# A change to a kernel

A Trainium2 kernel in Tile. Each change is traced through the code before it is run; then its result is given, and at the end why.

## The inputs

From the reference program:

~~~python
D_MODEL = 1024
BATCH = 1
SEQ = 512
DEPTH = 1
N_MIXERS = 4
QBLOCK = 128
NORM_EPS = 1e-6
NEG_BIG = -1e30
F32 = jnp.float32
DA_HEADS = 8
DA_HEAD_DIM = 64
DA_IN_WIDTH = 3 * DA_HEADS * 2 * DA_HEAD_DIM
NSA_HEADS = 16
NSA_KV_GROUPS = 2
NSA_HEAD_DIM = 64
NSA_QBLOCK = 64
CMP_BLOCK = 32
CMP_STRIDE = 16
CMP_HIDDEN = 256
SEL_BLOCK = 64
N_SELECT = 8
WINDOW = 512
NSA_IN_WIDTH = NSA_HEADS * NSA_HEAD_DIM + 6 * NSA_KV_GROUPS * NSA_HEAD_DIM + 3 * NSA_HEADS
GDN_HEADS = 8
GDN_HEAD_DIM = 128
GDN_CHUNK = 64
GDN_IN_WIDTH = 4 * GDN_HEADS * GDN_HEAD_DIM + 2 * GDN_HEADS
CONV_WIDTH = 4
LRU_WIDTH = D_MODEL
LRU_BLOCKS = 4
LRU_C = 8.0
N_GROUPS = 4
EXPERTS_PER_GROUP = 4
N_EXPERTS = N_GROUPS * EXPERTS_PER_GROUP
TOP_K_IN_GROUP = 2
D_EXPERT = 512
CTX_LEN = 256
GRID_W = 64
F_WIDTH = D_MODEL // 2
F_GROUPS = 4
F_GROUP_DIM = F_WIDTH // F_GROUPS
HEAD_DIM = 64
NA_WIDTH = D_MODEL - F_WIDTH
NA_HEADS = NA_WIDTH // HEAD_DIM
MIX_WIDTH = F_WIDTH + NA_WIDTH
WIN_ROWS_MAX = 8
def setup_inputs(seed=0):
    out = dict(first_inputs(seed))
    for name, value in second_inputs(seed + 1).items():
        if name != "x":
            out[name + "_2"] = value
    return out
def setup_inputs(seed=0):
    import zlib
    import numpy as np
    out = dict(_drawn_inputs(seed))
    spreads = {}
    factors = {'norm_ffn': 2.993,
     'da_q_norm': 4.668,
     'da_k_norm': 3.983,
     'da_lambda_q1': 2.874,
     'da_lambda_k2': 7.724,
     'da_subln': 3.412,
     'moe_b_group': 4.564,
     'moe_b_router': 8.0,
     'ctx_2': 2.855,
     'norm_g_2': 7.559,
     'b_ada_2': 3.702,
     'q_norm_g_2': 8.0,
     'k_norm_g_2': 8.0,
     'rel_bias_2': 40.174}
    for name, (base, spread) in spreads.items():
        noise = np.random.default_rng([zlib.crc32(name.encode()), seed]).standard_normal(out[name].shape)
        drawn = base * np.exp(spread * noise) if base else spread * noise
        out[name] = jnp.asarray(drawn.astype(out[name].dtype))
    for name, factor in factors.items():
        out[name] = (out[name] * factor).astype(out[name].dtype)
    return out
~~~

## The kernel

This version passes the check below. Parts that the changes do not touch are left out, as marked.

~~~python
import math
from contextlib import ExitStack
import numpy as np
import concourse.bass as bass
import concourse.tile as tile
from concourse import mybir
from concourse._compat import with_exitstack
F16 = mybir.dt.float16
F32 = mybir.dt.float32
I32 = mybir.dt.int32
AF = mybir.ActivationFunctionType
ALU = mybir.AluOpType
AX = mybir.AxisListType
PSUM = bass.MemoryType.PSUM
DRAM = bass.MemoryType.DRAM
P = 128
T = 512
D = 1024
NT = 4
KD = 8
EPS = 1e-6
NEG = -1e30
SW = 256.0
NE = 16
CAP = 96
NHALF = 257
def _table(items):
    t, n = {}, 0
    for name, w in items:
        t[name] = (n, n + w)
        n += w
    return t, n
COLS, NSMALL = _table((("qg", 1), ("kg", 1), ("subln", 1), ("g2", 8), ("cx", 8), ("cc", 8),
                       ("bada", 24), ("lam", 256), ("rb", 20), ("wr", 160), ("gffn", 8)))
CC, NCST = _table((("ident", 128), ("tri", 128), ("iota", CAP), ("lt4", 16), ("rc", 20), ("e96", NE), ("sel", 2),
                   ("hs", 8), ("gqs", 8), ("gks", 8)))
MASTER0 = 256.0
def _consts():
    c = np.zeros((P, NCST), np.float32)
    def put(name, a):
        c[:, CC[name][0]:CC[name][1]] = np.broadcast_to(np.asarray(a, np.float32), (P, CC[name][1] - CC[name][0]))
# ... lines 42 to 57 left out
    put("rc", np.concatenate([3.0 - np.arange(4), np.tile(1.0 - np.arange(4), 4)]))
# ... lines 59 to 77 left out
def _window(rel):
    q = np.arange(P)
    k = np.arange(256)
    dr = k[None, :] % 8 - q[:, None] % 8 + 7
    dc = np.clip(k[None, :] // 8 - 8 - q[:, None] // 8, -15, 15) + 15
    return rel[:, dr, dc].transpose(1, 0, 2).reshape(P, 8 * 256)
@with_exitstack
def block_kernel(ctx: ExitStack, tc: tile.TileContext, a, out, dbg=None):
    nc = tc.nc
    const = ctx.enter_context(tc.tile_pool(name="const", bufs=1))
    big = ctx.enter_context(tc.tile_pool(name="big", bufs=1))
    wk = ctx.enter_context(tc.tile_pool(name="wk", bufs=1))
    tiny = ctx.enter_context(tc.tile_pool(name="tiny", bufs=3))
    psm = ctx.enter_context(tc.tile_pool(name="psm", bufs=3, space=PSUM))
    pst = ctx.enter_context(tc.tile_pool(name="pst", bufs=2, space=PSUM))
    pss = ctx.enter_context(tc.tile_pool(name="pss", bufs=3, space=PSUM))
    dram = ctx.enter_context(tc.tile_pool(name="dram", bufs=1, space=DRAM))
    def bank(kind, name):
        return {"mm": psm, "tp": pst, "sc": pss}[kind].tile([P, 512], F32, tag=kind, name=name)
    def slot(name, dt=F32):
        t = big.tile([P, 2048], F32, tag="slot", bufs=18, name=name)
        return t if dt == F32 else t.bitcast(dt)
    class View:
        def __init__(self, parts):
            self.parts, self.n = parts, parts[0].shape[1]
        def __getitem__(self, idx):
            k = idx[1]
            if isinstance(k, slice):
                assert (k.stop - 1) // self.n == k.start // self.n
                i = k.start // self.n
                return self.parts[i][(idx[0], slice(k.start - i * self.n, k.stop - i * self.n)) + idx[2:]]
            return self.parts[k // self.n][(idx[0], k % self.n) + idx[2:]]
    def rows(name, n=NT):
        return View([slot(f"{name}{i}").rearrange("p (t d) -> p t d", t=2) for i in range(n // 2)])
    def hl_slots(name):
        ts = [slot(f"{name}{i}", F16).rearrange("p (v k t) -> p v k t", v=2, k=4) for i in range(2)]
        return ts, View([t[:, 0] for t in ts]), View([t[:, 1] for t in ts])
    def w4(name, dt=F32):
        t = wk.tile([P, D], F32, tag="w4", bufs=5, name=name)
        return t if dt == F32 else t.bitcast(dt)
    def w2(name):
        return wk.tile([P, 512], F32, tag="w2", bufs=6, name=name)
    def sqt(name):
        return wk.tile([P, 512], F32, tag="sq", bufs=2, name=name)
    def h15(name):
        return wk.tile([P, 768], F16, tag="h15", bufs=5, name=name)
    def mm(o, lhsT, rhs, start, stop):
        nc.tensor.matmul(o, lhsT=lhsT, rhs=rhs, start=start, stop=stop)
    def mm3(o, lh, ll, rh, rl, first, last):
        mm(o, lh, rh, first, False)
        mm(o, lh, rl, False, False)
        mm(o, ll, rh, False, last)
    def stt(o, in0, sc, in1, op0=ALU.mult, op1=ALU.add):
        return nc.vector.scalar_tensor_tensor(o, in0, sc, in1, op0=op0, op1=op1)
    def hilo(h, l, src, scale=1.0):
        nc.scalar.activation(h, src, AF.Copy, scale=scale)
        if isinstance(scale, float) and scale == 1.0:
            return nc.vector.tensor_tensor(l, src, h, op=ALU.subtract)
        return stt(l, src, scale, h, op1=ALU.subtract)
    x_in = rows("x_in")
    cst = const.tile([P, NCST], F32, name="cst")
    gmixB = w4("gmixB")
    sm = const.tile([P, NSMALL], F32, name="sm")
    def S(name, i=0, n=1):
        lo = COLS[name][0]
        return sm[:, lo + i:lo + i + n]
    def K(name, i=0, n=None):
        lo, hi = CC[name]
        return cst[:, lo + i:(hi if n is None else lo + i + n)]
    ident = K("ident")
    mhalf = const.tile([P, 8], F32, name="mhalf")
    nc.gpsimd.memset(mhalf, -0.5)
    def load(src, name, parts=1, q=None, between=()):
        n = 2048 // src.shape[2]
        ts = [slot(f"{name}{i}") for i in range(-(-src.shape[1] // n))]
        step = max(n // parts, 1)
        for i in range(0, src.shape[1], step):
            w = min(step, src.shape[1] - i)
            o = ts[i // n][:, i % n * src.shape[2]:(i % n + w) * src.shape[2]].rearrange("p (k n) -> p k n", k=w)
            (q or nc.sync).dma_start(o, src[:, i:i + w])
            if i // step < len(between):
                between[i // step]()
        return ts
    def cols(w, c):
        return w[:, c * 512:(c + 1) * 512].rearrange("(k p) n -> p k n", p=P)
    def rsqrt(ss, n, mult, eps, name):
        u = tiny.tile([P, n], F32, tag=f"rs{n}", name=name + "u")
        nc.vector.tensor_scalar(u, ss, mult, eps, op0=ALU.mult, op1=ALU.add)
        r = tiny.tile([P, n], F32, tag=f"rr{n}", name=name + "r")
        nc.gpsimd.tensor_tensor(r, u, mhalf[:, :n], op=ALU.pow)
        return r
    def row_squares(src, name):
        ss = tiny.tile([P, 1], F32, tag="ss", name=name + "ss")
        junk = sqt(name + "j").bitcast(F16)
        nc.scalar.activation(junk, src, AF.Square, accum_out=ss)
        return ss
    def row_rstd(src, name, scale=1.0):
        ss = row_squares(src, name)
        return rsqrt(ss, 1, 1.0 / (D * scale * scale), EPS / (scale * scale), name)
    def transpose_to(o, in_, n=P):
        nc.tensor.transpose(o, in_, ident[:n, :n])
    def flip_half(src, h, l, t, nm, scale, g):
        pt = bank("tp", f"{nm}{t}{g}")
        for k in range(4):
            transpose_to(pt[:, k * P:(k + 1) * P], src[:, (g * 4 + k) * P:(g * 4 + k + 1) * P])
        o = (slice(None), slice(g * 4, g * 4 + 4), slice(t * P, (t + 1) * P))
        hilo(h[o], l[o], pt.rearrange("p (k t) -> p k t", k=4), scale)
    def flip_rows(src, h, l, t, nm, scale):
        for g in range(2):
            flip_half(src, h, l, t, nm, scale, g)
    class Fill:
        def __init__(self, gen, total):
            self.gen, self.total, self.done, self.live = gen, total, 0, True
        def step(self, n=1):
            for _ in range(n):
                if self.live:
                    try:
                        next(self.gen)
                        self.done += 1
                    except StopIteration:
                        self.live = False
        def upto(self, frac):
            while self.live and self.done < frac * self.total:
                self.step()
        def drain(self):
            while self.live:
                self.step()
    def run_all(*gens):
        for g in gens:
            for _ in g:
                pass
    class Weights:
        def __init__(self, src, name, scale=SW, parts=1, q=None, between=(), pool=()):
            self.r = load(src, name, parts, q, between)
            self.s = []
            self.name, self.scale, self.pool, self.i = name, scale, pool, 0
            self.pieces = 2 * len(self.r)
# ... lines 215 to 230 left out
        def w(self):
            self.piece(self.pieces)
            return [View([t[:, v].rearrange("p (k n) -> p k n", n=512) for t in self.s]) for v in range(2)]
    DQ = 1.0 / (64.0 * SW)
    def heads_norm(ps, o, name, desc):
        sq = sqt(name + "sq")
        nc.scalar.activation(sq, ps, AF.Square)
        ss = tiny.tile([P, 8], F32, tag="ss8", name=name + "ss8")
        nc.vector.reduce_sum(ss, sq.rearrange("p (h d) -> p h d", d=64), axis=AX.X)
        r = rsqrt(ss, 8, 1.0 / 64, EPS / (desc * desc), name)
        return lambda: nc.vector.tensor_tensor(o.rearrange("p (h d) -> p h d", d=64), ps.rearrange("p (h d) -> p h d", d=64),
                                               r[:, :, None].to_broadcast([P, 8, 64]), op=ALU.mult)
    def pairs_T(nats, gain, th, tl, name):
        n = len(nats) * P
        for j in range(4):
            pt = bank("tp", f"{name}p{j}")
            for t, nat in enumerate(nats):
                transpose_to(pt[:, t * P:(t + 1) * P], nat[:, j * P:(j + 1) * P])
            hilo(th[:, j, :n], tl[:, j, :n], pt[:, :n], gain(j))
            yield
    def project(ah, al, t, w, name, kk=range(KD), every=KD, dense=False, then=()):
        ps = bank("sc" if dense and (t + dense) % 2 == 0 else "mm", name)
        s = slice(t * P, (t + 1) * P)
        for i, k in enumerate(kk):
            mm3(ps, ah[:, k, s], al[:, k, s], w[0][:, k, :], w[1][:, k, :], k == kk[0], k == kk[-1])
            if i % every == every - 1 and k != kk[-1]:
                yield
                while then:
                    then.pop()()
        return ps
    def turn(norm, nat, s, o, row=None):
        def go():
            norm()
            if row is not None:
                v = nat.rearrange("p (h d) -> p h d", d=64)
                nc.vector.tensor_tensor(v, v, row[:, None, :].to_broadcast([P, 8, 64]), op=ALU.mult)
            hilo(s[:, :512], s[:, 512:], nat, 64.0 if row is None else 1.0)
            nc.sync.dma_start_transpose(o, s)
        return go
# ... lines 270 to 291 left out
    def proj_plain(ah, al, n, w, evac, nm, nxt, every, late, dense=False):
        for t in range(n):
            ps = yield from project(ah, al, t, w.w, f"{nm}{t}", every=every, dense=dense)
            if t == 0 and late:
                yield from late.pop()
            evac(t, ps)
            if nxt:
                nxt.piece(-(-4 // n))
            yield
    _, hTh, hTl = hl_slots("hT")
    W = {}
    start = ExitStack()
    start.enter_context(tc.manual_schedule())
    def load_x(t):
        nc.sync.dma_start(x_in[:, t, :], a["x"][t * P:(t + 1) * P, :])
# ... lines 307 to 314 left out
    def x_scale(t):
        rs0[t] = row_rstd(x_in[:, t, :], f"n{t}")
    def x_norm(t):
        stt(x_in[:, t, :], x_in[:, t, :], rs0[t], gmixB, op1=ALU.mult)
    def x_flip(t, g):
        flip_half(x_in[:, t, :], hTh, hTl, t, "hp", 64.0, g)
    def q0_part(t, p):
        if p == 0:
            q0ps[t] = bank("sc" if t == 3 else "mm", f"q0{t}")
        w = W["q0"].s[p // 2].rearrange("p v (k n) -> p v k n", n=512)
        ts = slice(t * P, (t + 1) * P)
        for k in (2 * p, 2 * p + 1):
            mm3(q0ps[t], hTh[:, k, ts], hTl[:, k, ts], w[:, 0, k % 4, :], w[:, 1, k % 4, :], k == 0, k == KD - 1)
    def x_half(t):
        x_flip(t, 0)
        x_flip(t, 1)
# ... lines 331 to 359 left out
    lp = const.tile([P, 2], F32, name="lp")
# ... lines 361 to 364 left out
    csil = const.tile([P, KD, 32], F32, name="csil")
# ... lines 366 to 368 left out
    le = const.tile([P, 2], F32, name="le")
    nc.scalar.activation(le, lp, AF.Exp)
    lam = const.tile([P, 1], F32, name="lam")
    lt = const.tile([P, 1], F32, name="lt")
    nc.vector.tensor_sub(lt, le[:, 0:1], le[:, 1:2])
    nc.vector.tensor_scalar(lam, lt, 0.2, -1.0, op0=ALU.add, op1=ALU.mult)
    gq = const.tile([P, 8], F32, name="gq")
    gk = const.tile([P, 8], F32, name="gk")
# ... lines 377 to 380 left out
    wog = const.tile([P, 1], F32, name="wog")
    nc.vector.tensor_scalar_mul(wog, S("subln"), 0.8 * SW)
    tri = const.tile([P, P], F16, name="tri")
    nc.vector.tensor_copy(tri, K("tri"))
    ones = const.tile([P, P], F16, name="ones")
    nc.gpsimd.memset(ones, 1.0)
    misc = const.tile([P, 1152], F32, tag="misc", name="misc_a")
    master = misc[:, :512]
    nc.gpsimd.dma_start(master, a["master"])
    wrg = S("wr", 0, 160).rearrange("p (k n) -> p k n", k=KD)
    stt(wrg, wrg, 1.0 / 64.0, S("gffn", 0, 8)[:, :, None].to_broadcast([P, KD, 20]), op1=ALU.mult)
    start.close()
    vx = [slot(f"v{hf}", F16).rearrange("p (v t n) -> p v t n", v=2, t=NT) for hf in range(2)]
    QK = [None, None]
    def proj_qkv(hf, every, nxt):
# ... lines 396 to 399 left out
        yield from proj_heads(hTh, hTl, NT, W[f"q{hf}"], lambda j: gq[:, hf * 4 + j:hf * 4 + j + 1], qk[0], qk[1], DQ,
                              f"q{hf}", W[f"k{hf}"], every, late, None if hf else q0ps, not hf)
        if hf == 0:
            W["q1"] = Weights(cols(a["da_w_in"], 1), "wq1")
        yield from proj_heads(hTh, hTl, NT, W[f"k{hf}"], lambda j: gk[:, hf * 4 + j:hf * 4 + j + 1], qk[2], qk[3], DQ,
                              f"k{hf}", W[f"v{hf}"], every, late, None, 0 if hf else 2,
                              turned=QK[1][1].rearrange("p v j t -> p (v j) t") if hf else None)
        if hf == 0:
            W["k1"] = Weights(cols(a["da_w_in"], 3), "wk1")
        def evac(t, ps):
            hilo(vh[:, t, :], vl[:, t, :], ps, 1.0 / SW)
        yield from proj_plain(hTh, hTl, NT, W[f"v{hf}"], evac, f"v{hf}", nxt, every, late, not hf)
    def qkslot(hf):
        QK[hf] = [slot(f"{x}k{hf}", F16).rearrange("p (v j t) -> p v j t", v=2, j=4) for x in "qk"]
    def attention(hf, fill, last=None):
# ... lines 415 to 420 left out
        def scores(h, i):
            n = P * (i + 1)
            nm = f"{hf * 4 + h}{i}"
            pscs = [bank("sc", f"s{nm}{c}") for c in range(2)]
            for step in range(3):
                for c in range(2):
                    r = slice(c * 64, c * 64 + 64)
                    A = (qh, qh, ql)[step]
                    B = (kh, kl, kh)[step]
                    mm(pscs[c][:, :n], A[r, h, i * P:(i + 1) * P], B[r, h, :n], step == 0, step == 2)
            st[h, i] = pscs
        def soft1(h, i):
# ... lines 433 to 436 left out
            if i == 0:
                sums_h[h] = tiny.tile([P, 2, 4], F32, tag="sums", name="sums" + nm)
            sums = sums_h[h]
            pex = []
            for c, ps in enumerate(st[h, i]):
                z = w2(f"z{nm}{c}")
                mx = tiny.tile([P, 1], F32, tag="mx", name=f"mx{nm}{c}")
# ... lines 444 to 448 left out
        def soft2(h, i):
            n = P * (i + 1)
            nm = f"{hf * 4 + h}{i}"
            pex, sums = st[h, i], sums_h[h]
            rho = tiny.tile([P, 1], F32, tag="rho", name="rho" + nm)
            nc.vector.reciprocal(rho, sums[:, 1, i:i + 1])
            nc.vector.tensor_scalar(rho, rho, sums[:, 0, i:i + 1], lam, op0=ALU.mult, op1=ALU.mult)
            stt(pex[0][:, :n], pex[1][:, :n], rho, pex[0][:, :n])
            st[h, i] = pex[0]
        def flip(h, i):
            n = P * (i + 1)
            nm = f"{hf * 4 + h}{i}"
            pd = st[h, i]
            pt = bank("tp", "pt" + nm)
            for b in range(i + 1):
                transpose_to(pt[:, b * P:(b + 1) * P], pd[:, b * P:(b + 1) * P])
            pth, ptl = h15("pth" + nm), h15("ptl" + nm)
            hilo(pth[:, :n], ptl[:, :n], pt[:, :n], 256.0)
            st[h, i] = (pth, ptl)
        def values(h, i):
            if i == 0:
                pos[h] = bank("mm", f"o{hf * 4 + h}")
            pth, ptl = st.pop((h, i))
            hs = slice(h * P, (h + 1) * P)
            for b in range(i + 1):
                bs = slice(b * P, (b + 1) * P)
                mm3(pos[h][:, i * P:(i + 1) * P], pth[:, bs], ptl[:, bs], vh[:, b, hs], vl[:, b, hs], b == 0, b == i)
        def norm_o(h):
# ... lines 477 to 480 left out
            ss = tiny.tile([P, 4], F32, tag="oss", name=f"oss{head}")
            nc.vector.reduce_sum(ss, sq.rearrange("p (h d) -> p h d", d=P), axis=AX.X)
            ep = tiny.tile([P, 4], F32, tag="oep", name=f"oep{head}")
            s0 = sums_h[h][:, 0, :]
            stt(ep, s0, EPS * 128.0 * 16384.0 ** 2, s0, op1=ALU.mult)
            nc.vector.tensor_tensor(ss, ss, ep, op=ALU.add)
            r = rsqrt(ss, 4, 65536.0 / (128.0 * 16384.0 ** 2), 0.0, f"or{head}")
            pos[h] = (po, r)
        def scale_o(h):
            head = hf * 4 + h
            po, r = pos[h]
            on = w2(f"on{head}")
            nc.vector.tensor_tensor(on.rearrange("p (h d) -> p h d", d=P), po.rearrange("p (h d) -> p h d", d=P),
                                    r[:, :, None].to_broadcast([P, 4, P]), op=ALU.mult)
            pos[h] = on
        def flip_o(h):
            head = hf * 4 + h
            on = pos.pop(h)
            pt = bank("tp", f"ot{head}")
            for i in range(NT):
                transpose_to(pt[:, i * P:(i + 1) * P], on[:, i * P:(i + 1) * P])
            hilo(oTh[:, head, :].rearrange("p (c r) -> p c r", r=8), oTl[:, head, :].rearrange("p (c r) -> p c r", r=8),
                 pt.rearrange("p (r c) -> p c r", r=8))
        n = len(steps)
        for s in range(n + 4):
# ... lines 506 to 526 left out
    mod = const.tile([P, 24, 2], F32, name="mod")
    aff = const.tile([P, 2, KD], F32, name="aff")
    def modulation(n):
# ... lines 530 to 536 left out
        ar = sqt(f"ar{n}")
        nc.scalar.activation(ar, ps, AF.Copy)
        yield
        mp = bank("sc", f"modp{n}")
# ... lines 541 to 545 left out
    def modulated():
        ada = {n: modulation(n) for n in range(4)}
        order = (2, 3, 0, 1)
        for n in order[:2]:
            next(ada[n])
        for i in range(4):
            yield from ada[order[i]]
            if i + 2 < 4:
                next(ada[order[i + 2]])
            if i == 3:
                for v in range(2):
                    stt(aff[:, v, :], mod[:, 8:16, v], 1.0, S("g2", 0, 8), op0=ALU.add, op1=ALU.mult)
    qkslot(0)
    side = Fill(modulated(), 12)
# ... lines 560 to 564 left out
    def both():
        for i, _ in enumerate(proj_qkv(1, 2, None)):
            if i % 4 == 0:
                side.step()
            yield
# ... lines 570 to 572 left out
    XP = rows("XP")
    yps = {}
    def out_part(t, c, half, kk):
        if kk[0] == 0:
            yps[t, c] = bank("sc" if half and c else "mm", f"y{half}{t}{c}")
        s = slice(t * P, (t + 1) * P)
        wh, wl = ws[half].w
        for k in kk:
            mm3(yps[t, c], oTh[:, half * 4 + k, s], oTl[:, half * 4 + k, s], wh[:, 2 * k + c, :], wl[:, 2 * k + c, :], k == 0, k == 3)
    def out_add(t, c):
        cs = slice(c * 512, (c + 1) * 512)
        stt(XP[:, t, cs], yps[t, c], 1.0 / (64.0 * SW), XP[:, t, cs])
    def out_rows(t, c, half):
        out_part(t, c, half, [0, 1])
        if half == 0:
            yield
        out_part(t, c, half, [2, 3])
        out_add(t, c)
        yield
    def spread(col, o, nm):
        for c in range(2):
            ps = bank("mm", f"{nm}{c}")
            for q in range(4):
                mm(ps[:, q * P:(q + 1) * P], col(c * 4 + q).to_broadcast([P, P]), ident, True, True)
            nc.scalar.activation(o[:, c * 512:(c + 1) * 512], ps, AF.Copy)
            yield
    def wout(i):
        return Weights(a["da_w_out"][i * 512:(i + 1) * 512].rearrange("(k p) n -> p k n", p=P), f"wo{i}", wog)
    EW = []
    POOLED = {(0, 0): range(4), (0, 1): (0, 1), (0, 2): (3,)}
    def ahead(limit, q=None):
        while len(EW) < 3 * NE and sum(w.i < w.pieces for w in EW) < limit:
            e, j = divmod(len(EW), 3)
            nm = ("w_gate", "w_up", "w_down")[j]
            EW.append(Weights(a[nm][e].rearrange("(k p) n -> p k n", p=P), f"{nm}{e}", q=q, pool=POOLED.get((e, j), ())))
    def behind():
        xp = a["x"].rearrange("(r c) d -> c r d", r=8)
        for t in range(NT):
            nc.sync.dma_start(XP[:, t, :], xp[16 * t:16 * t + 16])
        ws.append(wout(1))
        for i in range(8):
            yield from out_rows(i // 2, i % 2, 0)
            if i >= 4:
                ws[1].piece(1)
    ws.append(wout(0))
    ws[0].piece(4)
    def split(i, n=1):
        for i in range(i, i + n):
            EW[i // 4].piece()
    def early(i):
        if i == 0:
            ahead(3)
        split((0, 2, 4)[i], (2, 2, 1)[i])
        if i < 2:
            out_part(i, 0, 1, [0, 1, 2])
            out_part(i, 1, 1, [0, 1, 2])
        else:
            out_part(2, 1, 1, [0, 1, 2])
    def behind1():
        for i, _ in enumerate(behind()):
            if i % 1 == 0:
                side.step()
            yield
        side.drain()
    attention(1, Fill(behind1(), 16), early)
    gates = {n: View([t.rearrange("p (k n) -> p k n", k=4) for t in load(cols(a["w_ada"], n), f"ada{n}")]) for n in (4, 5)}
    gp, gr, gm = {}, {}, {}
    def gates_mm(n):
        gp[n] = bank("sc", f"adap{n}")
        for k in range(KD):
            j = k % 4
            mm(gp[n][32 * j:32 * j + 32, :], csil[:, k, :], gates[n][:, k, :], k < 4, k >= 4)
    def gates_rows(n):
        gr[n] = sqt(f"ar{n}")
        nc.scalar.activation(gr[n], gp[n], AF.Copy)
    def gates_cols(n):
        gm[n] = bank("sc", f"modp{n}")
        for q in range(4):
            mm(gm[n][:, q * 2:q * 2 + 2], gr[n][:, q * P:(q + 1) * P], K("sel"), True, True)
    def gates_add(n):
        nc.vector.tensor_tensor(mod[:, n * 4:n * 4 + 4, :], gm[n][:, :8].rearrange("p (n v) -> p n v", v=2),
                                S("bada", n * 4, 4)[:, :, None].to_broadcast([P, 4, 2]), op=ALU.add)
    gainB = w4("gainB")
    nc.gpsimd.dma_start(gainB, a["norm_ffn"].partition_broadcast(P))
    XSh = const.tile([P, NT * D], F16, tag="late", name="XSh").rearrange("p (t d) -> p t d", t=NT)
    XS = [[XSh[:, t, :], w2(f"XSl{t}").bitcast(F16)] for t in range(NT)]
    y_d = dram.tile([NE * CAP, D], F32, name="y_d")
    x1_d = dram.tile([T, D], F32, name="x1_d")
    gx_d = dram.tile([1, D], F32, name="gx_d")
    x2_d = dram.tile([T, D], F32, name="x2_d")
    lgp = bank("mm", "lgp")
    xTs = {}
    rs = {}
    def row_norm(t):
        nc.scalar.dma_start(x1_d[t * P:(t + 1) * P, :], XP[:, t, :])
        rs[t] = row_rstd(XP[:, t, :], f"m{t}", 64.0)
    xg = {}
    def gained(t):
        xg[t] = w4(f"xs{t}")
        nc.vector.tensor_tensor(xg[t], XP[:, t, :], gainB, op=ALU.mult)
    def split_rows(t):
        nc.scalar.activation(XS[t][0], xg[t], AF.Copy, scale=rs[t])
        stt(XS[t][1], xg[t], rs[t], XS[t][0], op1=ALU.subtract)
    def scaled_rows(t):
        xs = w4(f"xs{t}")
        stt(xs, XP[:, t, :], rs[t], gainB, op1=ALU.mult)
        nc.scalar.activation(XS[t][0], xs, AF.Copy)
        nc.gpsimd.tensor_tensor(XS[t][1], xs, XS[t][0], op=ALU.subtract)
    def flip_x(t, g):
        if g == 0:
            xTs[t] = w4(f"xT{t}").rearrange("p (k t) -> p k t", k=KD)
        pt = bank("tp", f"xTp{t}{g}")
        for k in range(4):
            transpose_to(pt[:, k * P:(k + 1) * P], XP[:, t, (g * 4 + k) * P:(g * 4 + k + 1) * P])
        o, i = xTs[t][:, g * 4:g * 4 + 4, :], pt.rearrange("p (k t) -> p k t", k=4)
        if g == 0:
            nc.scalar.activation(o, i, AF.Copy)
        else:
            nc.vector.tensor_copy(o, i)
    lgq = {}
    def last_logits():
        lgq[0] = bank("sc", "lgq")
        return lgq[0][:, :20]
    def logits(t):
        o = lgp[:, t * 20:(t + 1) * 20] if t < NT - 1 else last_logits()
        for k in range(KD):
            mm(o, xTs[t][:, k, :], wrg[:, k, :], k == 0, k == KD - 1)
    route = ExitStack()
    route.enter_context(tc.manual_schedule())
    def out_rest(t, c):
        out_part(t, c, 1, [3] if t < 2 or (t, c) == (2, 1) else range(4))
        out_add(t, c)
    if dbg == "x1":
        for t in range(NT):
            out_rest(t, 0)
            out_rest(t, 1)
            nc.sync.dma_start(out[t * P:(t + 1) * P, :], XP[:, t, :])
        return
    mk = const.tile([P, 1152], F32, tag="misc", name="misc_m")
    off = [0]
    def t3(shape, dt=F32):
        n = int(np.prod(shape))
        v = mk[:, off[0]:off[0] + n]
        off[0] += n
        if dt != F32:
            v = v.bitcast(dt)[:, :n]
        if len(shape) > 1:
            names = "abcd"[:len(shape)]
            v = v.rearrange(f"p ({' '.join(names)}) -> p {' '.join(names)}", **{c: s for c, s in zip(names, shape)})
        return v
    lg = t3([4, 20])
    def biased(t):
        stt(lg[:, t, :], lgp[:, t * 20:(t + 1) * 20] if t < NT - 1 else lgq[0][:, :20], rs[t], S("rb", 0, 20))
    R = t3([4, 5, 4])
    A16 = t3([4, NE], F16)
    ge, df = h15("ge").rearrange("p (x n) -> p x n", x=2)[:, 0, :320], h15("df")[:, :400]
    ge = ge.rearrange("p (n e f) -> p n e f", e=4, f=4)
    df = df.rearrange("p (n e f) -> p n e f", e=4, f=5)
    nc.vector.tensor_copy(df[:, :, :, 4].rearrange("p (t b) e -> p t (b e)", b=5), K("rc")[:, None, :].to_broadcast([P, 4, 20]))
    def best(o, t, r, op):
        stt(o.rearrange("p (b e) -> p b e", b=4), R[:, t, 1:], r, R[:, t, 0][:, :, None].to_broadcast([P, 4, 4]), op0=op, op1=ALU.is_gt)
    def ranks(lo, hi):
        n = slice(lo * 5, hi * 5)
        w = (hi - lo) * 5
        v = lg[:, lo:hi].rearrange("p t (b e) -> p (t b) e", e=4)
        g = ge[:, n]
        nc.vector.tensor_tensor(g, v[:, :, None, :].to_broadcast([P, w, 4, 4]), v[:, :, :, None].to_broadcast([P, w, 4, 4]),
                                op=ALU.is_ge)
        nc.vector.tensor_tensor(g, g, K("lt4").rearrange("p (e f) -> p e f", e=4)[:, None].to_broadcast([P, w, 4, 4]), op=ALU.mult)
        nc.vector.tensor_tensor(df[:, n, :, :4], g, g.rearrange("p n e f -> p n f e"), op=ALU.subtract)
        nc.vector.reduce_sum(R[:, lo:hi].rearrange("p t b e -> p (t b) e"), df[:, n], axis=AX.X)
        for t in range(lo, hi):
            best(A16[:, t], t, 0.0, ALU.is_lt)
    out_rest(0, 0)
    out_rest(0, 1)
    row_norm(0)
    out_rest(1, 0)
    out_rest(1, 1)
    out_rest(2, 1)
    flip_x(0, 0)
    flip_x(0, 1)
    row_norm(1)
    out_rest(2, 0)
    scaled_rows(0)
    logits(0)
    flip_x(1, 0)
    flip_x(1, 1)
    row_norm(2)
    split(5)
    out_rest(3, 0)
    scaled_rows(1)
    logits(1)
    biased(0)
    flip_x(2, 0)
    flip_x(2, 1)
    out_part(3, 1, 1, range(4))
    scaled_rows(2)
    biased(1)
    out_add(3, 1)
    row_norm(3)
    gained(3)
    logits(2)
    flip_x(3, 0)
    flip_x(3, 1)
    biased(2)
    ranks(0, 3)
    gates_mm(4)
    logits(3)
    gates_mm(5)
    split_rows(3)
    gates_rows(4)
    biased(3)
    ranks(3, 4)
    ahead(5)
    pk = bank("sc", "pk")
    for t in range(NT):
        if t == NT - 1:
            gates_rows(5)
            gates_cols(4)
            gates_cols(5)
        o = pk[:, t * NE:(t + 1) * NE]
        mm(o, tri, A16[:, t, :], True, t == 0)
        for u in range(t):
            mm(o, ones, A16[:, u, :], False, u == t - 1)
    for t in range(NT):
        mm(pk[:, 64:64 + NE], ones, A16[:, t, :], t == 0, t == NT - 1)
    rkp = pk[:, :64].rearrange("p (t e) -> p t e", t=4)
    rkm = t3([4, NE])
    stt(rkm, A16, -4096.0, rkp)
    SE = {}
    def chosen(se, rank):
        nc.vector.tensor_tensor(se, rank.to_broadcast([P, 4, CAP]), K("iota")[:, None, :].to_broadcast([P, 4, CAP]),
                                op=ALU.is_equal)
    def slots_of(e):
        SE[e] = h15(f"se{e}")[:, :4 * CAP].rearrange("p (t c) -> p t c", t=4)
        chosen(SE[e], rkm[:, :, e:e + 1])
    def picked(pt, se, g):
        for k in range(4):
            ds_ = slice((g * 4 + k) * P, (g * 4 + k + 1) * P)
            for t in range(NT):
                for v in range(2):
                    mm(pt[:, k * CAP:(k + 1) * CAP], XS[t][v][:, ds_], se[:, t, :], t + v == 0, t + v == NT)
    DG = 1.0 / (64.0 * SW)
    HS = 16.0
    W4 = 4 * CAP
    xgs, ht, psg = {}, {}, {}
    def pick(e):
        h, l = h15(f"xgh{e}"), h15(f"xgl{e}")
        for g in range(2):
            pt = bank("tp", f"xgp{e}{g}")
            picked(pt, SE[e], g)
            last = hilo(h[:, g * W4:(g + 1) * W4], l[:, g * W4:(g + 1) * W4], pt[:, :W4])
        xgs[e] = [v.rearrange("p (k t) -> p k t", k=KD) for v in (h, l)]
        return last
    def hidden(e, j, nxt):
        wh, wl = EW[3 * e + j].w
        h, l = xgs[e]
        ps = bank("mm", f"gu{j}_{e}")
        for m in range(4):
            ms = slice(m * P, (m + 1) * P)
            o = ps[:, m * CAP:(m + 1) * CAP]
            for k in range(KD):
                mm(o, wh[:, k, ms], h[:, k, :], k == 0, False)
                mm(o, wh[:, k, ms], l[:, k, :], False, False)
                mm(o, wl[:, k, ms], h[:, k, :], False, k == KD - 1)
            if nxt:
                nxt.piece()
        psg[e, j] = ps
    def silu(e):
        sg = w2(f"sg{e}")
        nc.scalar.activation(sg[:, :W4], psg[e, 0][:, :W4], AF.Silu, scale=DG)
        ht[e] = sg
    def gated(e):
        sg = ht[e]
        stt(sg[:, :W4], psg[e, 1][:, :W4], DG * HS, sg[:, :W4], op1=ALU.mult)
        hx = h15(f"hx{e}")
        hilo(hx[:, :W4], hx[:, W4:], sg[:, :W4])
        ht[e] = hx
    def down(e, nxt):
        hh, hl = ht[e][:, :W4], ht[e][:, W4:]
        wh, wl = EW[3 * e + 2].w
        y = w4(f"y{e}")
        for c in range(2):
            ps = bank("sc", f"yp{e}{c}")
            for f in range(4):
                fs = slice(f * CAP, (f + 1) * CAP)
                mm3(ps[:CAP, :], hh[:, fs], hl[:, fs], wh[:, 2 * f + c, :], wl[:, 2 * f + c, :], f == 0, f == 3)
            if nxt:
                nxt.piece(2)
            cs = slice(c * 512, (c + 1) * 512)
            nc.scalar.activation(y[:CAP, cs], ps[:CAP, :], AF.Copy, scale=1.0 / (HS * SW))
        nc.gpsimd.dma_start(y_d[e * CAP:(e + 1) * CAP, :], y[:CAP, :])
    slots_of(0)
    split(6, 2)
    routed = pick(0)
    split(8, 4)
    route.close()
    rest = ExitStack()
    rest.enter_context(tc.issue_after(routed.ins))
    slots_of(1)
    gates_add(4)
    gates_add(5)
    lgg = lg[:, :, 0:4]
    mg = t3([4])
    nc.vector.reduce_max(mg, lgg, axis=AX.X)
    OH = t3([2, 4, NE])
    pp = t3([2, 4, NE])
    m12 = t3([2, 4])
    for j in range(2):
        for t in range(NT):
            best(OH[:, j, t], t, j - 2.0, ALU.is_equal)
    nc.vector.tensor_tensor(pp, OH, lg[:, None, :, 4:].to_broadcast([P, 2, 4, NE]), op=ALU.mult)
    nc.vector.reduce_sum(m12, pp, axis=AX.X)
    ex = t3([4, 4])
    nc.vector.tensor_tensor(ex, lgg, mg[:, :, None].to_broadcast([P, 4, 4]), op=ALU.subtract)
    nc.scalar.activation(ex, ex, AF.Exp)
    gate = t3([4])
    nc.vector.reduce_sum(gate, ex, axis=AX.X)
    nc.vector.reciprocal(gate, gate)
    wt = t3([2, 4])
# ... lines 893 to 911 left out
    posi = t3([2, 4], I32)
    stt(posi, rsel, CAP - 1.0, esel, op0=ALU.min)
    wmain = t3([2, 4])
    stt(wmain, rsel, float(CAP), wt, op0=ALU.is_lt, op1=ALU.mult)
    rest.close()
    for e in range(NE - 2):
# ... lines 918 to 923 left out
        if e > 0:
            down(e - 1, nxt)
        else:
            nxt.piece(4)
        ahead(5)
# ... lines 929 to 951 left out
    XP = rows("XQ")
    for t in range(NT):
        nc.sync.dma_start(XP[:, t, :], x1_d[t * P:(t + 1) * P, :])
    css = [row_squares(crow[t], f"cn{t}") for t in range(2)]
    hidden(e, 1, None)
# ... lines 957 to 964 left out
    with tc.If(most > CAP):
        rj, w16, tmp = t3([4, NE]), t3([4, NE]), t3([4, NE])
        nc.vector.tensor_copy(rj, rkm)
        for j in range(2):
            nc.vector.tensor_tensor(w16 if j == 0 else tmp, OH[:, j], wt[:, j, :, None].to_broadcast([P, 4, NE]), op=ALU.mult)
        nc.vector.tensor_tensor(w16, w16, tmp, op=ALU.add)
        y2_d = dram.tile([CAP, D], F32, name="y2_d")
        rr, rw, ri = t3([4]), t3([4]), t3([4], I32)
        with tc.For_i(1, (T + CAP - 1) // CAP, 1):
            nc.vector.tensor_scalar(rj, rj, -float(CAP), None, op0=ALU.add)
            with tc.For_i(0, NE, 1) as e:
                se = h15("xse")[:, :W4].rearrange("p (t c) -> p t c", t=4)
                chosen(se, rj[:, :, 0:1])
                xgT = w4("xxgT")[:, :KD * CAP].rearrange("p (k t) -> p k t", k=KD)
                for g in range(2):
                    pt = bank("tp", f"xxgp{g}")
                    picked(pt, se, g)
                    nc.vector.tensor_scalar(xgT[:, g * 4:g * 4 + 4, :].rearrange("p k t -> p (k t)"), pt[:, :W4], 1.0 / 64.0,
                                            None, op0=ALU.mult)
                pgu = []
                for j, nm in enumerate(("w_gate", "w_up")):
# ... lines 986 to 988 left out
                    for m in range(4):
                        for k in range(KD):
                            mm(ps[:, m * CAP:(m + 1) * CAP], r[:, k, m * P:(m + 1) * P], xgT[:, k, :], k == 0, k == KD - 1)
                    pgu.append(ps)
                sg = w2("xsg")
                nc.scalar.activation(sg[:, :W4], pgu[0][:, :W4], AF.Silu)
                nc.vector.tensor_tensor(sg[:, :W4], pgu[1][:, :W4], sg[:, :W4], op=ALU.mult)
                r = View([t.rearrange("p (k n) -> p k n", k=2) for t in load(
                    a["w_down"][bass.ds(e, 1)].rearrange("o (k p) n -> p (o k) n", p=P), "xw_down")])
                y = w4("xy")
                for c in range(2):
                    ps = bank("sc", f"xyp{c}")
                    cs = slice(c * 512, (c + 1) * 512)
                    for f in range(4):
                        mm(ps[:CAP, :], sg[:, f * CAP:(f + 1) * CAP], r[:, f, cs], f == 0, f == 3)
                    nc.vector.tensor_copy(y[:CAP, cs], ps[:CAP, :])
                nc.sync.dma_start(y2_d[:, :], y[:CAP, :])
                nc.vector.tensor_scalar(rr, rj[:, :, 0], 4096.0, None, op0=ALU.add)
                nc.vector.tensor_scalar(ri, rr, 0.0, CAP - 1.0, op0=ALU.max, op1=ALU.min)
                stt(rw, rr, 0.0, w16[:, :, 0], op0=ALU.is_ge, op1=ALU.mult)
                stt(rw, rr, float(CAP), rw, op0=ALU.is_lt, op1=ALU.mult)
                for t in range(NT):
                    yg = w4(f"xyg{t}")
                    nc.gpsimd.indirect_dma_start(out=yg[:, :], out_offset=None, in_=y2_d[:, :],
                                                 in_offset=bass.IndirectOffsetOnAxis(ap=ri[:, t:t + 1], axis=0))
                    stt(XP[:, t, :], yg, rw[:, t:t + 1], XP[:, t, :])
                for v in (rj, w16):
                    nc.vector.tensor_copy(tmp, v)
# ... lines 1017 to 1019 left out
    def fetch(t):
        for j in range(2):
            nc.gpsimd.indirect_dma_start(out=yg[j][:, t, :], out_offset=None, in_=y_d[:, :],
                                         in_offset=bass.IndirectOffsetOnAxis(ap=posi[:, j, t:t + 1], axis=0))
    def combined(t):
        for j in range(2):
            stt(XP[:, t, :], yg[j][:, t, :], wmain[:, j, t:t + 1], XP[:, t, :])
    if dbg == "x2":
        tail.close()
        down(NE - 1, None)
        for t in range(NT):
            fetch(t)
            combined(t)
            nc.sync.dma_start(out[t * P:(t + 1) * P, :], XP[:, t, :])
        return
    cnT = const.tile([P, 4096], F16, tag="late", name="cnT")
    cnh, cnl = (cnT[:, i * 2048:(i + 1) * 2048].rearrange("p (k t) -> p k t", k=KD) for i in range(2))
    def context_cols(k):
        pt = bank("tp", f"cnp{k}")
        for t in range(2):
            transpose_to(pt[:, t * P:(t + 1) * P], crow[t][:, k * P:(k + 1) * P])
        u = sqt(f"cnu{k}")[:, :256]
        nc.scalar.activation(u, pt[:, :256], AF.Identity, scale=aff[:, 1, k:k + 1], bias=mod[:, k, 1:2])
        hilo(cnh[:, k, :], cnl[:, k, :], u, 16.0)
    kvc16 = slot("kvc", F16)
# ... lines 1045 to 1049 left out
    def row_scale(t):
        rr[t] = row_rstd(XP[:, t, :], f"xn{t}")
        nc.scalar.dma_start(x2_d[t * P:(t + 1) * P, :], XP[:, t, :])
    def row_affine(t):
        x = w4(f"xr{t}")
        stt(x, XP[:, t, :], rr[t], AB[0], op1=ALU.mult)
        nc.vector.tensor_tensor(x, x, AB[1], op=ALU.add)
        xr[t] = x
    def row_flip(t):
        flip_rows(xr[t], xh, xl, t, "xnp", 16.0)
    def evac_vc(t, ps):
        hilo(vch[:, t, :], vcl[:, t, :], ps, 1.0 / SW)
    late = []
    cps = {}
    def project_c(nm, t, kk=range(KD)):
        if kk[0] == 0:
            cps[nm, t] = bank("sc" if nm == "vc" else "mm", f"{nm}{t}")
        w = W[nm[0]].w
        s = slice(t * P, (t + 1) * P)
        for k in kk:
            mm3(cps[nm, t], cnh[:, k, s], cnl[:, k, s], w[0][:, k, :], w[1][:, k, :], k == 0, k == KD - 1)
    def load_bias(j):
        nb = lc[:, 1024:1536]
        nc.gpsimd.dma_start(nb, a["nbias"][:, j * 512:(j + 1) * 512])
        nc.gpsimd.tensor_scalar(nb, nb, 2048.0, None, op0=ALU.mult)
    for t in range(NT):
        fetch(t)
# ... lines 1077 to 1104 left out
    evac_vc(0, cps["vc", 0])
    cnat = w4("kcnat")
    row_flip(2)
    evac_vc(1, cps["vc", 1])
    kcn = [heads_norm(cps["kc", t], cnat[:, t * 512:(t + 1) * 512], f"kc{t}", D2) for t in range(2)]
    row_flip(3)
    csp = w4("kcsp", F16)
    for t, f in enumerate(kcn):
        turn(f, cnat[:, t * 512:(t + 1) * 512], csp[:, t * 1024:(t + 1) * 1024],
# ... lines 1114 to 1117 left out
    maskb = const.tile([P, 1152], F32, tag="misc", name="misc_b")
    mask = maskb[:, :768]
    nc.sync.dma_start(mask, a["mask"])
    lc = const.tile([P, 2048], F32, tag="late", name="late_b")
    nbm = [lc[:, i * 512:(i + 1) * 512] for i in range(2)]
    for t in nbm:
        nc.gpsimd.memset(t[:, 256:], 0.0)
    load_bias(0)
    tail.close()
    gxc = const.tile([P, KD], F32, name="gxc")
    nc.vector.tensor_scalar(gxc, mod[:, 16:24, 0], 1.0 / (4.0 * SW), None, op0=ALU.mult)
    nc.gpsimd.dma_start(gx_d[0, :].rearrange("(k p) -> p k", p=P), gxc)
    qkx = [slot(f"{x}kx", F16).rearrange("p (v j t) -> p v j t", v=2, j=4) for x in "qk"]
    qxh, qxl, kxh, kxl = (x[:, v] for x in qkx for v in range(2))
    run_all(proj_heads(xh, xl, NT, W["k"], None, None, None, D2, "kx", None, KD, late, None, True,
                       turned=qkx[1].rearrange("p v j t -> p (v j) t")))
    xw = w4("xw", F16).rearrange("p (v k t) -> p v k t", v=2, k=KD)
    for s0, o in ((448, 0), (0, 64)):
        for i in range(2):
            nc.scalar.activation(xw[:, :, 4 * i:4 * i + 4, o:o + 64], xnT[i][:, :, :, s0:s0 + 64], AF.Copy)
    xw = [xw[:, v] for v in range(2)]
    W["ng"] = Weights(cols(a["w_in"], 5), "ngw")
# ... lines 1140 to 1142 left out
    for i, b in enumerate((1, 2, 3, 0)):
        ps = bank("sc" if i % 2 else "mm", f"vx{b}")
        vw = W["v"].w
        for k in range(KD):
            bh, bl = (v[:, k, :] for v in xw) if b == 0 else (v[:, k, 128 * b - 64:128 * b + 64] for v in (xh, xl))
            mm3(ps, bh, bl, vw[0][:, k, :], vw[1][:, k, :], k == 0, k == KD - 1)
        hilo(vxh[:, b, :], vxl[:, b, :], ps, 1.0 / SW)
# ... lines 1150 to 1153 left out
    for t in range(NT):
        s = slice(t * P, (t + 1) * P)
        ps = bank("sc" if t % 2 else "mm", f"ng{t}")
        gw = W["ng"].w
        for k in range(KD):
# ... lines 1159 to 1164 left out
    SC = 1.0 / 65536.0
    def fourier():
        dft = w2("dft")[:, :256]
        nc.gpsimd.dma_start(dft, a["dfg"])
        hilo(dfg[:, 0], dfg[:, 1], dft, 1024.0)
        abh, abl = (w4(f"ab{i}", F16).rearrange("p (s g c) -> p s g c", s=2, g=4) for i in range(2))
# ... lines 1171 to 1220 left out
        nys = const.tile([1, 257], F16, name="nys")
# ... lines 1222 to 1248 left out
        def fouriered(t):
            s = slice(t * P, (t + 1) * P)
            ps = bank("mm", f"fo{t}")
            for g in range(4):
                mm3(ps, yT[:, 0, g, s], yT[:, 1, g, s], f4.w[0][:, g, :], f4.w[1][:, g, :], g == 0, g == 3)
            yield
            fg = fos[t]
            stt(fg[:, 512:], ps, D2, fg[:, :512], op1=ALU.mult)
            src = fg[:, :512].bitcast(F16)
            hilo(src[:, :512], src[:, 512:], fg[:, 512:], 4.0)
            nc.sync.dma_start_transpose(cT[0].rearrange("p v k t -> p (v k) t")[:, :, s], src)
            yield
# ... lines 1261 to 1272 left out
    ISC = 1.0 / 2048.0
    KEYS = [[(0, 448, 64), (64, 0, 192)], [(0, 64, 256)], [(0, 192, 256)], [(0, 320, 192), (192, 0, 64)]]
    VB = [[0, 1], [1, 2], [2, 3], [3, 0]]
    def neighbours(fill):
# ... lines 1277 to 1279 left out
        def scores(j, t):
            pscs = [bank("sc", f"ns{t}{j}{c}") for c in range(2)]
            for (o, s0, n), (bh, bl) in [(x, (kxh, kxl)) for x in KEYS[t]] + [((256, 0, 256), (kch, kcl))]:
                for step in range(3):
                    for c in range(2):
                        r = slice(c * 64, c * 64 + 64)
                        A = (qxh, qxh, qxl)[step]
                        B = (bh, bl, bh)[step]
                        mm(pscs[c][:, o:o + n], A[r, j, t * P:(t + 1) * P], B[r, j, s0:s0 + n], step == 0, step == 2)
            st[j, t] = pscs
        def soft(j, t):
            if t == 0:
# ... lines 1292 to 1294 left out
                pos[j, "s"] = tiny.tile([P, 8], F32, tag="nsum", name=f"nsum{j}")
            sums = pos[j, "s"]
            zs = []
            for c in range(2):
# ... lines 1299 to 1304 left out
                mx = tiny.tile([P, 1], F32, tag="mx", name="mx" + nm)
# ... lines 1306 to 1311 left out
        def flip(j, t):
            for c in range(2):
                src = ring[t % 2][:, 0, c]
                stt(src[:, 512:], st[j, t][c], 256.0, src[:, :512], op1=ALU.subtract)
                nc.sync.dma_start_transpose(ring[t % 2][:, 1, c].rearrange("p (b q) -> p b q", q=P), src)
        def values(j, t):
            if t == 0:
                pos[j] = bank("mm", f"na{j}")
            for c in range(2):
                pth, ptl = (ring[t % 2][:, 1, c, v * 512:(v + 1) * 512] for v in range(2))
                hs = slice((2 * j + c) * 64, (2 * j + c + 1) * 64)
                os_ = slice((2 * t + c) * 64, (2 * t + c + 1) * 64)
                for b in range(4):
                    bs = slice(b * P, (b + 1) * P)
                    vh, vl, vb = (vxh, vxl, VB[t][b]) if b < 2 else (vch, vcl, b - 2)
                    mm3(pos[j][:, os_], pth[:, bs], ptl[:, bs], vh[:, vb, hs], vl[:, vb, hs], b == 0, b == 3)
        def gated_o(j):
            rc = tiny.tile([P, 8], F32, tag="nrc", name=f"nrc{j}")
            nc.vector.reciprocal(rc, pos[j, "s"])
            nc.vector.tensor_scalar(rc, rc, 1.0 / 4096.0, None, op0=ALU.mult)
            on = sqt(f"non{j}")
            nc.vector.tensor_tensor(on.rearrange("p (h d) -> p h d", d=64), pos[j].rearrange("p (h d) -> p h d", d=64),
                                    rc[:, :, None].to_broadcast([P, 8, 64]), op=ALU.mult)
            nc.vector.tensor_tensor(on.rearrange("p (t d) -> p t d", t=4), on.rearrange("p (t d) -> p t d", t=4),
                                    ng[:, :, j * P:(j + 1) * P], op=ALU.mult)
            pos[j] = on
        def flip_o(j):
            pt = bank("tp", f"nT{j}")
            for t in range(NT):
                transpose_to(pt[:, t * P:(t + 1) * P], pos[j][:, t * P:(t + 1) * P])
            hilo(cTh[:, 4 + j, :], cTl[:, 4 + j, :], pt, 4.0)
# ... lines 1343 to 1363 left out
    XP = rows("XR")
# ... lines 1365 to 1389 left out
def host_arrays(i):
# ... lines 1391 to 1393 left out
    parts = {
        "qg": np.tile(f("da_q_norm")[0], 2)[:, None],
        "kg": np.tile(f("da_k_norm")[0], 2)[:, None],
# ... lines 1397 to 1413 left out
def kernel(**inputs):
# ... lines 1415 to 1419 left out
    for n, v in arrays.items():
        aps[n[3:]] = nc.dram_tensor(n, v.shape, mybir.dt.from_np(v.dtype), kind="ExternalInput").ap()
    out = nc.dram_tensor("out", (T, D), F32, kind="ExternalOutput").ap()
# ... lines 1423 to 1427 left out
~~~

## The check

Each version is built for the chip and then run in the instruction-level simulator with its race detector on. The run must end, and the outputs must be finite and agree with the reference within bounds. A version can fail by a data race, a semaphore race, a deadlock, NaN or inf, wrong values, a read of memory that it has not written, or a refusal by the build. The simulator fills memory that was never written with NaN and refuses most reads of bytes that still belong to an earlier tile. Tile gives a tile its slot at its first write; tiles of one tag take their slots in the order in which the code first writes them, while other ready work may be reordered; a deadlock over slots is found when the kernel is built. The race detector takes semaphore waits and drains, with what follows from them, as order. Queue order serves between TensorE's matmuls and transposes, except in the row-tile case below; on another engine it does not order a compute instruction's write after an earlier compute instruction's read, whatever the distance. It also counts as data races, when nothing orders them, two engines on one PSUM bank and 32-partition quadrant, reads included; two matmuls from different row tiles of one tiling mode into one bank and quadrant; and two Pool instructions in which different Q7 cores both read or both write the same 16 partitions, the cores being counted from each operand's start partition. A wait on an engine's compute instruction covers its earlier compute instructions. Most reads of SBUF or PSUM bytes last written under another tensor's name are refused, padding included.

## Change 1, to the kernel above

~~~diff
--- before.py
+++ after.py
@@ -670,14 +670,18 @@
     def gained(t):
         xg[t] = w4(f"xs{t}")
         nc.vector.tensor_tensor(xg[t], XP[:, t, :], gainB, op=ALU.mult)
-    def split_rows(t):
+    def high_rows(t):
         nc.scalar.activation(XS[t][0], xg[t], AF.Copy, scale=rs[t])
+    def low_rows(t):
         stt(XS[t][1], xg[t], rs[t], XS[t][0], op1=ALU.subtract)
     def scaled_rows(t):
-        xs = w4(f"xs{t}")
-        stt(xs, XP[:, t, :], rs[t], gainB, op1=ALU.mult)
-        nc.scalar.activation(XS[t][0], xs, AF.Copy)
-        nc.gpsimd.tensor_tensor(XS[t][1], xs, XS[t][0], op=ALU.subtract)
+        xg[t] = w4(f"xs{t}")
+        stt(xg[t], XP[:, t, :], rs[t], gainB, op1=ALU.mult)
+        if t < 2:
+            halves(t)
+    def halves(t):
+        nc.scalar.activation(XS[t][0], xg[t], AF.Copy)
+        (nc.gpsimd if t == 2 else nc.vector).tensor_tensor(XS[t][1], xg[t], XS[t][0], op=ALU.subtract)
     def flip_x(t, g):
         if g == 0:
             xTs[t] = w4(f"xT{t}").rearrange("p (k t) -> p k t", k=KD)
@@ -745,7 +749,9 @@
             best(A16[:, t], t, 0.0, ALU.is_lt)
     out_rest(0, 0)
     out_rest(0, 1)
+    gates_mm(4)
     row_norm(0)
+    gates_rows(4)
     out_rest(1, 0)
     out_rest(1, 1)
     out_rest(2, 1)
@@ -769,27 +775,23 @@
     scaled_rows(2)
     biased(1)
     out_add(3, 1)
+    gained(3)
     row_norm(3)
-    gained(3)
     logits(2)
     flip_x(3, 0)
     flip_x(3, 1)
+    halves(2)
     biased(2)
     ranks(0, 3)
-    gates_mm(4)
     logits(3)
+    gates_cols(4)
     gates_mm(5)
-    split_rows(3)
-    gates_rows(4)
+    high_rows(3)
     biased(3)
     ranks(3, 4)
     ahead(5)
     pk = bank("sc", "pk")
     for t in range(NT):
-        if t == NT - 1:
-            gates_rows(5)
-            gates_cols(4)
-            gates_cols(5)
         o = pk[:, t * NE:(t + 1) * NE]
         mm(o, tri, A16[:, t, :], True, t == 0)
         for u in range(t):
@@ -807,11 +809,11 @@
         SE[e] = h15(f"se{e}")[:, :4 * CAP].rearrange("p (t c) -> p t c", t=4)
         chosen(SE[e], rkm[:, :, e:e + 1])
     def picked(pt, se, g):
-        for k in range(4):
-            ds_ = slice((g * 4 + k) * P, (g * 4 + k + 1) * P)
-            for t in range(NT):
+        for t in range(NT):
+            for k in range(4):
+                ds_ = slice((g * 4 + k) * P, (g * 4 + k + 1) * P)
                 for v in range(2):
-                    mm(pt[:, k * CAP:(k + 1) * CAP], XS[t][v][:, ds_], se[:, t, :], t + v == 0, t + v == NT)
+                    mm(pt[:, k * CAP:(k + 1) * CAP], XS[t][v][:, ds_], se[:, t, :], t + k + v == 0, t + k + v == NT + 3)
     DG = 1.0 / (64.0 * SW)
     HS = 16.0
     W4 = 4 * CAP
@@ -863,8 +865,11 @@
             nc.scalar.activation(y[:CAP, cs], ps[:CAP, :], AF.Copy, scale=1.0 / (HS * SW))
         nc.gpsimd.dma_start(y_d[e * CAP:(e + 1) * CAP, :], y[:CAP, :])
     slots_of(0)
+    low_rows(3)
+    gates_rows(5)
     split(6, 2)
     routed = pick(0)
+    gates_cols(5)
     split(8, 4)
     route.close()
     rest = ExitStack()
~~~

### Trace

1. Hunks in order.
- `split_rows` becomes `high_rows` (ScalarE) and `low_rows` (VectorE). `scaled_rows` stores `xg[t]` (tag w4). `halves` holds the split: VectorE for t<2, GpSimd for t=2.
- `gates_mm(4)` and `gates_rows(4)` move up around `row_norm(0)`: one sc bank, one sq tile.
- `gained(3)` goes ahead of `row_norm(3)`; `halves(2)` comes after `flip_x(3,1)`; `gates_cols(4)` follows `logits(3)`; `high_rows(3)` replaces `split_rows(3)`.
- The gates calls leave the `pk` loop.
- `picked` gets t outermost and k inside, with new start and stop conditions (tp bank).
- `low_rows(3)` and `gates_rows(5)` follow `slots_of(0)`; `gates_cols(5)` follows `pick(0)`.

2. `high_rows`, `low_rows`, `halves`: is each byte written before it is read? For t=0 and 1, `stt(xg[t], ...)` runs, then `halves(t)` writes `XS[t][0]` and then `XS[t][1]`. For t=2, `xg[2]` is written in `scaled_rows(2)` and `halves(2)` follows. For t=3, `gained(3)` writes `xg[3]`, `high_rows(3)` writes `XS[3][0]`, and `low_rows(3)` writes `XS[3][1]`. All precede `routed = pick(0)`, so all eight XS operands exist under their own names. Operands are SBUF, fp32 and fp16, starting at partition 0; the one Pool subtraction touches no PSUM, and both its inputs and its output start on the same core. For t=3 the scale is applied as `scale=rs[t]` and again in `low_rows`, the same arithmetic as `split_rows`.

3. Tag w4, five slots. First writes in order: gainB, xT0, xs0, xT1, xs1, xT2, xs2, xs3, xT3. The first five fill the pool. xT2 needs xT0 (ended by `logits(0)`) or xs0 (ended by `halves(0)`), both earlier. xs2 takes the other. At `gained(3)`, `logits(1)` and `halves(1)` are already written, so two slots come free; xs3 takes one and xT3 the other. Live at that point: gainB (ending at `gained(3)`), xT2, xs2, xs3, xT3. Keeping xs2 until `halves(2)` fits. xs3 lasts until `low_rows(3)`; the printed next taker is y0 in `down(0)`, later.

4. Tag sq, two slots. The order is now junk0, ar4, junk1, junk2, junk3, then ar5. ar4 is held until `gates_cols(4)`, after `row_norm(3)`. Could junk2 need ar4's slot? Under strict rotation it would, and ScalarE would wait on a TensorE instruction that itself needs `flip_x(3,0)` from ScalarE. But slots come from a pool of free ones. The w4 list confirms it: in the kernel before the change, xT2 is the sixth tile while gainB is still needed by `scaled_rows(2)`, so rotation would already have hung. The junks therefore reuse one slot, each released by its own `activation`. ar5 comes after `gates_cols(4)`, so two slots suffice.

5. Tag sc, three banks. `early` leaves y(0,1), y(1,1), y(2,1) live. `out_rest(0, 1)` ends with `out_add`, freeing the first, and `gates_mm(4)` follows it. gp4 is released by `gates_rows(4)`. y(1,1) and y(2,1) are released by their own `out_rest`. y(3,1) is written next and released at `out_add(3, 1)`. lgq takes a bank in `logits(3)`, gm4 the second, gp5 the third. pk is the fourth tile; it needs lgq, whose only reader `biased(3)` stands before it. Then gm4, gp5, pk are live. gm5 is written in `gates_cols(5)`, after `gates_rows(5)` has read gp5. Then gm4, pk, gm5 are live, and `gates_add(4)` and `gates_add(5)` stand before the first `down`. No circular wait appears.

6. Could `gates_mm(4)` wait on a load whose slots are freed only later in TensorE's order? `gates` is loaded after `attention(1, ...)`. From printed lines the big slots then held are: XP 2, output weight halves 2, expert raw 4 (matrices 1 and 2), expert split tiles about 3, and attention output about 2. That is 13, and the four gate slots make 17 of 18. The body of `piece` and the declarations in `attention` are left out, so this is an estimate. On it, the gate load needs nothing freed by `out_rest(1, 0)` or later. `csil` is written long before.

7. `picked`, run by hand with NT=4. Start is `t + k + v == 0`: only (0,0,0). Stop is `t + k + v == NT + 3`, or 7: only (3,3,1), the last. Columns for k are 96k to 96k+95, all inside 384 of the bank's 512. The suspicion is that regions k=1..3 never get a start and add onto old transpose data. The Trainium skill's PSUM page says a `first_mm` matmul clears the written bits of the whole 2 KiB bank on the quadrants it writes. `XS[t][v][:, ds_]` has 128 columns, so all four quadrants are cleared. At (0,1,0) columns 96..191 have clear bits, so that matmul overwrites and sets them; (0,1,1) adds. A middle trip (2,2,1) adds to columns 192..287. (3,3,1) adds to the last region. The page names this very idiom for disjoint column groups, and no other start occurs in the bank meanwhile. Each region sums the same eight products as before, in the same t,v order. The overflow block's `picked` behaves alike, with a fresh start per `pt`.

8. TensorE, row tiles and collisions. `picked` contracts over 128 partitions, a full row tile. `gates_mm` writes four column quadrants, each with its own start (`k < 4`) and one accumulation (`k >= 4`). gp4, gm4, gp5, pk and gm5 are separate banks while live, so the ScalarE and VectorE readers never share a bank with a live write of another tile; Tile's waits order reuse.

9. Tag rr1, three buffers. `rs[3]` needs `rs[0]` released; its readers `scaled_rows(0)` and `biased(0)` precede `row_norm(3)`. `low_rows(3)` reads `rs[3]` later, and no fourth tile follows before it. For w2, the order XSl0..XSl3 stays, with `sg0` afterwards; four of six slots are held.

10. ScalarE and TensorE order near the end: `high_rows(3)` waits for `rs[3]` and `xg[3]`; `gates_rows(5)` waits for gp5, issued before pk. `pick(0)` waits for `low_rows(3)` on VectorE, which waits only on `high_rows(3)`. `gates_cols(5)` waits for ar5. `gates_add` stays inside the block queued after `routed.ins`, and both of its inputs are issued before `route.close()`. No engine waits on work behind itself.

11. Weighing. No printed line yields a fault. The riskiest new access is the unstarted accumulation into columns 96..383; it is closed by the bank-wide clear from the single start at `t + k + v == 0`. Next is ar4's long hold of one sq slot, closed by free-pool allocation. The forecast is a pass, with remaining doubt from the left-out slot accounting.

Verdict before the run: it passes the check (chance of passing: 86 in 100).

### Result

The version passed the check. It also gave the right result on a Trainium2 chip.

## Why change 1 passed

A near version deadlocked:

~~~text
DeadlockException: Deadlock detected!
Tile adap4_2810 (needed by I-2811, InstMatmult from kernel.py::125) is waiting for a slot of tag 'sc' of pool 'pss' (bufs=3); all of that tag's slots are held by y101_2724, y111_2753, y121_2767.
Tile w_up10_3052 (needed by I-3054, InstDMACopy from kernel.py::157) is waiting for a slot of tag 'slot' of pool 'big' (bufs=18); all of that tag's slots are held by XP0_1910, XP1_1911, ada40_2784, ada41_2785, ada50_2788, ada51_2789, oT1_740, w_down00_2703, w_down01_2704, w_gate0s0_2707, w_gate0s1_2736, w_gate10_3048, w_gate11_3049, w_up00_2699, w_up01_2700, w_up0s0_2763, wo1s0_2393, wo1s1_2608.
[cut]
~~~

From that version to this one:

~~~diff
--- before.py
+++ after.py
@@ -748,7 +748,7 @@
         for t in range(lo, hi):
             best(A16[:, t], t, 0.0, ALU.is_lt)
-    gates_mm(4)
     out_rest(0, 0)
     out_rest(0, 1)
+    gates_mm(4)
     row_norm(0)
     gates_rows(4)
@@ -814,5 +814,5 @@
                 ds_ = slice((g * 4 + k) * P, (g * 4 + k + 1) * P)
                 for v in range(2):
-                    mm(pt[:, k * CAP:(k + 1) * CAP], XS[t][v][:, ds_], se[:, t, :], t + v == 0, t + v == NT)
+                    mm(pt[:, k * CAP:(k + 1) * CAP], XS[t][v][:, ds_], se[:, t, :], t + k + v == 0, t + k + v == NT + 3)
     DG = 1.0 / (64.0 * SW)
     HS = 16.0
~~~

The easiest break was the three-bank `sc` tag. `early` leaves `y101`, `y111` and `y121` open, filling `pss` (bufs=3). Under `tc.manual_schedule()`, the near version put `gates_mm(4)` before `out_rest(0, 0)`. Its first matmul needed a fourth bank, while the remaining matmuls into `y101` stood behind it on TensorE, and the VectorE `out_add` that releases `y101` waits for them. The message names exactly that: `adap4_2810` waiting, with those three holders. This version puts `gates_mm(4)` after `out_rest(0, 1)`, whose `out_add(0, 1)` releases `y101`. The rule (under a manual schedule, a tile's slot must be freed by work that waits for nothing behind the tile's first write on that write's engine) comes from the code's order and the message. The `w_up10_3052` line is likely a knock-on: `ada40_2784` and `ada41_2785`, read by `gates_mm(4)`, are among the holders.

The second risk is `picked`. With t outermost, `t + v == 0` would start all four k regions. By the Trainium skill's PSUM page each start clears the whole bank's bits, so at t=1 regions k=0..2 would overwrite their t=0 terms (not run: the build stopped first). `t + k + v == 0` leaves one start, and the other regions overwrite on clear bits.

The trace in hindsight. Step 5 decided it, placing `gates_mm(4)` after the `out_add` that frees a bank; step 7 closed the PSUM starts.

Step 6 rests on left-out lines and a guess. In the near version's list its "attention output about 2" is one, `oT1_740`; so "13" is 12 and "17 of 18" is 16, before the two `w_gate1` tiles, likely from `ahead(5)`. Its conclusion stands.

Step 10: "waits only on `high_rows(3)`" is false. `low_rows(3)` also reads `xg[3]` and `rs[3]`, the latter from GpSimd; both are issued earlier, so no cycle follows.

The pass settles step 6's slot doubt and step 4's long hold of ar4.

To carry over. When a matmul is moved up inside a manual schedule, list the open tiles of its PSUM tag at that point and check that one is released by work that waits for no matmul behind it on TensorE. When loops sharing a bank are interchanged, recount the starts.
